# A change to a kernel

A Trainium2 kernel in raw Bass. Each change is traced through the code before it is run; then its result is given, and at the end why.

## The inputs

From the reference program:

~~~python
D_MODEL = 1024
BATCH = 1
SEQ = 1024
DEPTH = 2
DEC_BATCH = 8
DEC_SEQ = 4
PAST_LEN = 512
PAGE_SIZE = 128
MIX_W = D_MODEL
A_W = MIX_W // 2
B_W = MIX_W // 2
C_W = MIX_W // 2
ATT_W = MIX_W // 2
CHUNK = 128
A_GROUPS = A_W // CHUNK
A_GROUP_W = A_W // A_GROUPS
CONV_W = 3
POOL_WINDOWS = (2, 4, 8, 16)
C_GROUPS = len(POOL_WINDOWS)
C_GROUP_W = C_W // C_GROUPS
POOL_HIST = max(POOL_WINDOWS) - 1
HEAD_DIM = 64
N_HEADS = ATT_W // HEAD_DIM
IDX_HEADS = 8
IDX_DIM = 64
TOPK_MAX = 256
Q_BLOCK = 128
ROPE_THETA = 500000.0
D_FF = ((8 * D_MODEL // 3 + 127) // 128) * 128
N_EVEN = (DEPTH + 1) // 2
N_ODD = DEPTH // 2
ALPHA = (2.0 * DEPTH) ** 0.25
BETA = (8.0 * DEPTH) ** -0.25
LN_EPS = 1e-5
ATT_SCALE = HEAD_DIM ** -0.5
E_U = 0
E_V = E_U + A_W
E_B = E_V + A_W
E_C = E_B + B_W
E_H = E_C + B_W
EVEN_COLS = E_H + B_W
O_P = 0
O_Q = O_P + C_W
O_K = O_Q + ATT_W
O_V = O_K + ATT_W
O_QI = O_V + ATT_W
O_KI = O_QI + IDX_HEADS * IDX_DIM
O_WI = O_KI + IDX_DIM
~~~

The reference program's inputs, by name, type and shape:

~~~text
x_prompt: float32 [1, 1024, 1024]
x_sample: float32 [8, 4, 1024]
state_b_conv: float32 [1, 8, 2, 512]
state_c_pool: float32 [1, 8, 15, 512]
cache_k: float32 [1, 40, 128, 8, 64]
cache_v: float32 [1, 40, 128, 8, 64]
cache_kidx: float32 [1, 40, 128, 64]
state_ffn_conv: float32 [2, 8, 2, 5632]
page_table: int32 [8, 4]
w_in_even: float32 [1, 1024, 2560]
a_ln_g: float32 [1, 512]
a_ln_b: float32 [1, 512]
a_ws: float32 [1, 4, 128, 128]
a_bs: float32 [1, 4, 128]
b_conv_w: float32 [1, 3, 512]
w_out_even: float32 [1, 1024, 1024]
w_in_odd: float32 [1, 1024, 2632]
c_w: float32 [1, 4, 128, 128]
c_scale: float32 [1, 512]
w_out_odd: float32 [1, 1024, 1024]
ln_mix_g: float32 [2, 1024]
ln_mix_b: float32 [2, 1024]
ffn_w_up: float32 [2, 1024, 5632]
ffn_conv_w: float32 [2, 3, 5632]
ffn_conv_b: float32 [2, 5632]
ffn_w_down: float32 [2, 2816, 1024]
ln_ffn_g: float32 [2, 1024]
ln_ffn_b: float32 [2, 1024]
~~~

## The kernel

This version passes the check below. Parts that the changes do not touch are left out, as marked.

~~~python
from contextlib import ExitStack
import concourse.bass as bass
from concourse import mybir
ALU = mybir.AluOpType
ACT = mybir.ActivationFunctionType
AXX = mybir.AxisListType.X
F32 = mybir.dt.float32
F32R = mybir.dt.float32r
BF16 = mybir.dt.bfloat16
I32 = mybir.dt.int32
U32 = mybir.dt.uint32
U16 = mybir.dt.uint16
I8 = mybir.dt.int8
P = 128
NP = 1024
SEQS, DEC = 8, 4
NS = SEQS * DEC
NT = NP + NS
# ... lines 19 to 22 left out
HEADS, HD = 8, 64
# ... lines 24 to 29 left out
EXTW = HIST + NP + SEQS * (HIST + DEC)
# ... lines 31 to 43 left out
GA, GB = 0, 1
HALF = 512
WID = (HALF, NT - HALF)
COL = (slice(0, HALF), slice(HALF, NT))
BC = WID[1] // 2
EXTG = (HIST + HALF, HIST + HALF + SEQS * (HIST + DEC))
PEXG = (PH + HALF, PH + HALF + SEQS * (PH + DEC))
# ... lines 51 to 58 left out
F1A = I1B + 22
O1B = F1A + FFN_SLABS
# ... lines 61 to 63 left out
PASSES = (F0A, F0B, F1A, F1B)
# ... lines 65 to 70 left out
GROUP_OF = ([None] * 20 + [GA] * KD + [GB] * KD + [GA] * FFN_SLABS + [GB] * BLOCK0 + [GA] * 22 + [GB] * (FFN_SLABS - BLOCK0)
            + [GA] * KD + [GB] * 22 + [GA] * FFN_SLABS + [GB] * (KD + FFN_SLABS))
# ... lines 73 to 80 left out
NORM_GROUP = (GA, GB, GA, GB, GA, GA, GB, GB)
# ... lines 82 to 92 left out
S_DOTS, S_FIRST = 4, 20
S_ROUNDS = dict(zip(range(F1A + S_DOTS + 3, F1A + S_FIRST - 1), [2] + [1] * 8 + [2] * 3))
B_FIRST, B_PERIOD = 74, 4
TOPA = dict(zip(range(I1A + 16, F0C + 26), [2] * 32))
TOP45 = dict(zip(list(range(F1A + 2, F1A + 7)) + list(range(F1A + 10, F1A + 42)),
# ... lines 98 to 103 left out
STEPS67 = dict(enumerate([(F1A + m, 1) for m in range(10, 36)] + [(F1A + m, end) for m in (36, 37) for end in range(2)]
                         + [(F1A + m, 1) for m in (38, 39, 40)] + [(F1A + 41, 0)] + [(F1A + m, 1) for m in range(41, 53)]
                         + [(F1A + 53, 0)]))
# ... lines 107 to 110 left out
def units_at(n, end):
    if F0C <= n < O1A:
        p, first, begins, x0, x1 = 2 * (n - F0C) + end, 0, [A_FIRST + A_PERIOD * r for r in range(16)], 6, 9
    elif F1A <= n < O1B:
        p, first, x0, x1 = 2 * (n - F1A) + end, 32, 5, 7
# ... lines 116 to 122 left out
def dots_at(n, end):
# ... lines 124 to 129 left out
    if I1B + 19 <= n < F1A + DOTS67:
        return [24 + 2 * (n - I1B - 19)]
    if F1A + DOTS67 <= n < F1A + DOTS67 + 8:
        return [32 + 2 * (n - F1A - DOTS67)]
    return []
QUAD = SEQS // 2
def sample_at(n):
    a = n - F1A - S_FIRST
    return ([g for g in range(2) if a == (QUAD + 2, 2 * SEQS - QUAD - 1)[g]], [a - SEQS] if SEQS <= a < 2 * SEQS else [],
            [a] if 0 <= a < SEQS else [], [g for g in range(2) if a == QUAD * g + QUAD - 1])
def kept_at(n):
    a = n - F1A - S_FIRST
# ... lines 142 to 147 left out
FAR = -1.0e30
def build(nc, io):
    with ExitStack() as ctx:
        def sem(name):
            return ctx.enter_context(nc.semaphore(name))
# ... lines 153 to 160 left out
        def fixed(name, shape, dt):
            t = at(name, shape, dt, top[0])
            top[0] += size(shape, dt)
            return t
        def region(start, *tensors):
            out = []
            for name, shape, dt in tensors:
                out.append(at(name, shape, dt, start))
                start += size(shape, dt)
            return out, start
        x_off = top[0]
        XH = fixed("XH", [P, KD, NT], F32R)
        xl_off = top[0]
        XL = fixed("XL", [P, KD, NT], F32R)
        XLF = at("XLF", [P, KD, NT], F32, xl_off)
        z_off = top[0]
        Z = fixed("Z", [P, KD, NT], F32)
        ring = top[0]
        top[0] += 3 * 8192
        RAW = [at(f"RAW{s}", [P, KD, P], F32, ring + 8192 * s) for s in range(3)]
        WL = [at(f"WL{s}", [P, KD, P], F32R, ring + 8192 * s) for s in range(3)]
        WH = [at(f"WH{s}", [P, KD, P], F32R, ring + 8192 * s + 4096) for s in range(3)]
        ident = fixed("ident", [P, P], F32)
        onesd = fixed("onesd", [P, P], F32)
# ... lines 185 to 190 stand in the diff
        G = top[0]
        END = nc.sbuf_usable_end
        ROW = NT * 4
        def piece(base, m):
            return base + m * ROW + HALF * 4
        T6 = G + 16 * ROW
        W6 = (EXTW * 4 + 31) // 32 * 32
        PAREA = T6 + 6 * W6
        MH = at("MH", [P, KD, NT], F32R, G)
        ML = at("ML", [P, KD, NT], F32R, G + 8 * ROW)
        gv = [at(f"gv{j}", [P, NT], F32, G + j * ROW) for j in range(2)]
        (lng, lnb), _ = region(G + 8 * ROW, ("lng", [P, 512], F32), ("lnb", [P, 512], F32))
        U = at("U", [P, 4, NT], F32, z_off)
        vtok = at("vtok", [P, 8, 512], F32, z_off + 4 * ROW)
        cf = at("cf", [P, NT], F32, T6)
        bext = at("bext", [P, EXTW], F32, T6 + W6)
        bcv = at("bcv", [P, CW], F32, T6 + 2 * W6)
        (vst, vmv, vrs, bh, bd), _ = region(T6 + 3 * W6, ("vst", [P, 9, 6], F32), ("vmv", [P, 9, 2], F32),
                                        ("vrs", [P, 9], F32), ("bh", [P, 4, SEQS, 2], F32), ("bd", [NS, 4, NS], F32))
        (vtoks, wsT, bsb, bw), pend = region(
# ... lines 211 to 220 left out
        (HH0, HL0), h_end = region(H, ("HH0", [P, NB, WID[1]], F32R), ("HL0", [P, NB, WID[1]], F32R))
# ... lines 222 to 225 left out
        (fpar0, fhist, fst, carry0, hfB), fend = region(
            h_end, ("fpar0", [P, 2 * FC, 4], F32), ("fhist", [P, 2 * FC, SEQS, 2], F32), ("fst", [P, 2 * FC, 18], F32),
            ("carry0", [P, 2 * FC, 2], F32), ("hfB", [P, WID[1]], F32))
        (peA0, peA1, peA2, RQ0, RQ1, cw0, icnt, RCA, RSA, qfA0, qfA1, shA, wiA), e = region(
            H, *[(f"peA{j}", [P, PEXG[0]], F32) for j in range(3)], ("RQ0", [P, 4 * P], F32), ("RQ1", [P, 4 * P], F32),
            ("cw0", [P, 4, P], F32), ("icnt", [P, 4, 16], F32), ("RCA", [P, HALF], F32), ("RSA", [P, HALF], F32),
            ("qfA0", [P, HALF], F32), ("qfA1", [P, HALF], F32), ("shA", [P, HALF], F32), ("wiA", [HEADS, HALF], F32))
# ... lines 233 to 242 left out
        (QB_, QIB_), T0 = region(H, ("QB_", [P, 4, WID[1]], F32), ("QIB_", [P, 4, WID[1]], F32))
# ... lines 244 to 246 left out
        (RCB, RSB, qfB0, qfB1, shB, phist, pst, peB2), e = region(
            r0_off + 2 * NP * 4, ("RCB", [P, WID[1]], F32), ("RSB", [P, WID[1]], F32), ("qfB0", [P, WID[1]], F32),
            ("qfB1", [P, WID[1]], F32), ("shB", [P, WID[1]], F32), ("phist", [P, 4, SEQS, PH], F32), ("pst", [P, 4, 9, PH], F32),
            ("peB2", [P, PEXG[1]], F32))
        assert e <= q_end, (e, q_end)
        wiB = at("wiB", [HEADS, WID[1]], F32, back)
# ... lines 253 to 255 left out
        Q_ = (QA_, QB_)
        QI_ = (QIA_, QIB_)
        pext = ((peA0, peA1, peA2), (peB0, peB1, peB2))
        spill = [at(f"spill{j}", [P, WID[1]], F32, piece(z_off, j)) for j in range(2)]
        pooledS = [at(f"pooledS{j}", [P, WID[1]], F32, piece(z_off, 2 + j)) for j in range(2)]
# ... lines 261 to 276 left out
        (QIs, hsum, cmask, wrow), e = region(
            piece(x_off, 4), ("QIs", [P, SEQS, NS], F32), ("hsum", [P, 2, NS], F32), ("cmask", [NS, NS], F32),
# ... lines 279 to 282 left out
        assert e <= piece(z_off, 7) + WID[1] * 4
# ... lines 284 to 298 left out
        QBs = [at(f"QBs{c}", [P, SEQS * NS], F32, piece(z_off, 5 + c // 2) + c % 2 * SEQS * NS * 4) for c in range(4)]
        PRB = at("PRB", [P, NP], F32, T0 - 4 * WID[1] * 4)
        PTB = at("PTB", [P, 8, P], F32, T0 - 4 * WID[1] * 4 + NP * 4)
        PRB2 = at("PRB2", [P, NP], F32, r0_off)
        PTB2 = at("PTB2", [P, 8, P], F32, G + 16384 + 2048 + 4 * ROW)
        pooledB = at("pooledB", [P, 4, WID[1]], F32, T0)
        cw1 = at("cw1", [P, 4, P], F32, T0 + 4 * WID[1] * 4)
        assert T0 + 4 * WID[1] * 4 + 4 * P * 4 <= r0_off
        def norm_scratch(q, offs):
            names = ("zs", "zq", "sqa", "sqb")
            return [at(f"{x}{q}", [P, WID[NORM_GROUP[q]]], F32, o) for x, o in zip(names, offs)]
        def in_line(start, w=WID[1]):
            return [start + j * w * 4 for j in range(4)]
        LNS = [norm_scratch(q, offs) for q, offs in enumerate((
            in_line(T6), in_line(T6 + 4 * WID[1] * 4), in_line(T6 + 4 * WID[1] * 4), in_line(back), in_line(T0, HALF),
# ... lines 314 to 332 left out
        def spans(gr, bank):
            if gr == GA:
                return [(PS[:, bank, 0:HALF], slice(0, HALF))]
            return [(PS[:, bank + c, 0:BC], slice(c * BC, (c + 1) * BC)) for c in range(2)]
        def wide(gr, bank):
            return PS[:, bank, 0:HALF] if gr == GA else PS[:, bank:bank + 2, 0:BC]
        def chunks(n):
            if GROUP_OF[n] is None:
                return [(bank_set(n % 2)[:, c, :], slice(c * TW, (c + 1) * TW)) for c in range(TC)]
# ... lines 342 to 368 left out
        wis = nc.dram_tensor("wi_rows", (SEQS, HEADS, DEC), F32, kind="Internal").ap()
        xb_rows = nc.dram_tensor("xb_rows", (P, KD, WID[1]), F32, kind="Internal").ap()
        pooled_rows = nc.dram_tensor("pooled_rows", (P, 4, WID[1]), F32, kind="Internal").ap()
# ... lines 372 to 384 left out
        z_pre, sq_done, zs_done, zq_done = (sem(n) for n in ("z_input", "z_squared", "z_summed", "squares_summed"))
        ln_mean, ln_sq, ln_m, ln_var, ln_sd, ln_rstd, ln_diag, ln_mb, ln_rb, ln_a, ln_sub, ln_d, ln_z = (
            sem("ln_" + n) for n in ("mean", "meansq", "mean_kept", "var", "dev", "rstd", "diagonals", "mean_spread",
                                     "rstd_spread", "mean_copied", "centred", "scaled", "out"))
        gated = sem("ffn_gated")
        fpar_in, ext_hist, tap, conv_done, st_done, silu_done, hmul, h_hi, h_lo = (
            sem("ffn_" + n) for n in ("params_in", "history", "tap", "conv", "state", "silu", "hidden", "hidden_high", "hidden_rest"))
        edge_zero = sem("ffn_edge_cleared")
        out_done = sem("outputs_written")
        fst_out = sem("ffn_state_written")
        rope_in, l1_in, cw_in, phist_in, phist_set, pwin, pooled, pst_set, pst_out = (
            sem(n) for n in ("rope_tables_in", "l1_params_in", "c_weights_in", "pool_history_in", "pool_history_set",
                             "pool_window", "pooled", "pool_state_set", "pool_state_written"))
        za_set, xb_set, zb_in, pooled_in = (
            sem(n) for n in ("residual_a_set", "residual_b_set", "residual_b_in", "pooled_b_in"))
        xb_out = [sem("residual_b_out0"), sem("residual_b_out1")]
        pooled_out = [sem("pooled_b_out0"), sem("pooled_b_out1")]
        sv_kept, sv_turned = sem("sa_values_kept"), sem("sa_values_turned")
        weighted = sem("i_weighted")
        pool_zero = sem("pool_edge_cleared")
# ... lines 405 to 412 stand in the diff
        dot_mm, dot_relu, sc_acc, sc_barred, top_, mb_set, mb_early = (
# ... lines 414 to 420 stand in the diff
            sem("pa_" + n) for n in ("logits", "max", "exp", "rsum", "probs", "turned", "probs_turned", "values", "high", "rest"))
        kv_out = sem("kv_written")
        block = ctx.enter_context(nc.Block())
        def wait_emptied(eng, n):
            eng.wait_ge(evac_done[n % 2], n // 2 + 2)
        def three(ap):
            return ap.rearrange("p (c t) -> p c t", c=TC)
        def sample_cols(row, first, width, n, prompt=HALF):
            a = first + prompt
            return row[:, a:a + SEQS * width].rearrange("p (s w) -> p s w", s=SEQS)[:, :, width - n:width]
        def parts(row, hist=0):
            return [row[:, hist:hist + 2 * TW].rearrange("p (c t) -> p c t", c=2),
                    row[:, hist + 2 * TW:hist + NP],
                    sample_cols(row, hist, hist + DEC, DEC, NP)]
        def bank_parts(j):
            bank = bank_set(j)
            return [bank[:, 0:2, :], bank[:, 2, 0:NP - 2 * TW],
                    bank[:, 2, NP - 2 * TW:TW].rearrange("p (s q) -> p s q", s=SEQS)]
        def group_parts(row, gr, hist):
            if gr == GA:
                return [row[:, hist:hist + HALF]]
            return [row[:, hist:hist + BC], row[:, hist + BC:hist + HALF], sample_cols(row, hist, hist + DEC, DEC)]
# ... lines 443 to 452 left out
        def ffn_place(pz):
            if pz == 2:
                return (extA0, extA1), (cvA0, cvA1), hfA, lambda q: HHA[q][:, :], lambda q: HLA[q][:, :]
            w = WID[pz % 2]
# ... lines 457 to 466 left out
        def _(sp):
# ... lines 468 to 478 left out
            for dst, name in ((lng[:, :], "lng"), (lnb[:, :], "lnb"), (wsT[:, :, :], "wsT"), (bd[:, :, :], "bd"),
                              (bsb[:, :, :], "bsb"), (bw[:, :, :], "bw"), (bh[:, :, :, :], "bh"), (lnp[:, :, :, :], "lnp")):
                sp.dma_start(dst, io[name]).then_inc(mix_in, 16)
# ... lines 482 to 498 left out
            for n in range(3, STEPS):
                load_slab(n)
                if I1B + 16 <= n < I1B + 22:
                    if n == I1B + 16:
                        sp.wait_ge(pt_in, 16)
# ... lines 504 to 506 left out
                if F1A + 3 <= n < F1A + 5:
                    for j in range(2):
                        sp.wait_ge(pooled_out[j], 32)
                    index_pages(n - F1A + 3)
                if n == F1A + S_FIRST - 2:
# ... lines 512 to 514 left out
                if n == F1A + S_FIRST - 1:
                    key_pages(1)
                a = n - 3 - F1A - S_FIRST
# ... lines 518 to 524 left out
        def _(pe):
# ... lines 526 to 618 left out
            def weights_turn(gr):
# ... lines 620 to 625 left out
                for t in range(4):
                    mm = pe.transpose(PS[:, bank, t * HEADS:(t + 1) * HEADS], wiT[gr][0:HEADS, t * P:(t + 1) * P],
                                      ident[0:HEADS, 0:HEADS])
# ... lines 629 to 635 left out
            def values_turn_b(v):
                f, bank = 30 + 2 * v, 4 + 2 * (v % 2)
                row = qf[GB][v % 2]
# ... lines 639 to 645 left out
                pe.transpose(PS[0:NS, bank + 1, 0:P], row[:, HALF:WID[1]], ident[:, :]).then_inc(turned, 1)
            def sample_dots(s):
                o = PS[32 * (s % 4):32 * (s % 4) + 32, :, :]
                pe.matmul(o[:, 1, :], QIs[:, s, :], kix[s][:, :], start=True, stop=True)
                pe.matmul(o[:, 3, 0:NS], QIs[:, s, :], KI[:, NP:NT], start=True, stop=True).then_inc(sdot, 1)
            def sample_sums():
                pe.wait_ge(sconst_in, 48)
                pe.wait_ge(srelu, 2)
                for half, cols in ((1, slice(0, PAST)), (3, slice(PAST, SK))):
                    for g in range(2):
                        mm = pe.matmul(PS[0:NS, half, 0:cols.stop - cols.start], hsum[:, g, :], rab[g][:, cols],
                                       start=(g == 0), stop=(g == 1))
                mm.then_inc(ssum, 1)
            def dots(t):
# ... lines 660 to 662 left out
                if t == 0:
                    pe.wait_ge(roped, 7)
                if t == 16:
                    pe.wait_ge(roped, 20)
# ... lines 667 to 671 left out
                for a in range(0, n, 512):
                    w = min(512, n - a)
                    for j in range(2):
                        half = slice(64 * j, 64 * j + 64)
                        mm = pe.matmul(dots_of(t + j)[:, a:a + w], QI_[b // 4][half, t % 8 // 2, q0:q0 + P], KI[half, a:a + w],
# ... lines 677 to 679 left out
            def sample_logits(s):
                g, x = s // QUAD, s % QUAD
                if s == 0:
                    pe.wait_ge(qb_set, 8)
                    pe.wait_ge(sb_set, 2)
                    pe.wait_ge(rep_in, 16 * SEQS)
# ... lines 686 to 690 left out
                for cols in (slice(0, PAST), slice(PAST, SK)):
                    for c in range(4):
                        keys = pages_of(s)[:, c, HALF:2 * HALF] if cols.start == 0 else K[:, c, NP:NT]
                        mm = pe.matmul(both[32 * c:32 * c + 32, cols], QBs[c][:, at0:at0 + 32], keys, start=(x == 0), stop=False)
                mm.then_inc(slg, 1)
                if x == QUAD - 1:
                    for cols in (slice(0, PAST), slice(PAST, SK)):
# ... lines 698 to 725 left out
            def logits(es):
# ... lines 727 to 729 left out
                if e == 32:
                    pe.wait_ge(roped, 28)
                    pe.wait_ge(sexp, 2)
                    pe.wait_ge(ste, 4)
                if e == 0:
                    pe.wait_ge(roped, 15)
# ... lines 736 to 739 left out
                for a in range(0, n, 512):
                    w = min(512, n - a)
                    for x in es:
                        half, c = slice(64 * (x % 2), 64 * (x % 2) + 64), x % 8 // 2
                        mm = pe.matmul(logits_of(x)[:, a:a + w], Q_[b // 4][half, c, q0:q0 + P], K[half, c, a:a + w],
# ... lines 745 to 790 left out
            def beside(n, end):
# ... lines 792 to 799 left out
                if (n, end) == (I1B + 10, 0):
                    weights_turn(GB)
# ... lines 802 to 804 left out
                if (n, end) == (F1A + S_DOTS, 1):
                    pe.wait_ge(qib_set, 8)
# ... lines 807 to 809 left out
                if (n, end) == (F1A + S_DOTS + 1, 1):
# ... lines 811 to 813 left out
                if (n, end) == (F1A + S_DOTS + 2, 1):
# ... lines 815 to 866 left out
            for gr in (GA, GB):
# ... lines 868 to 877 left out
            odd(GB)
            ffn(2, ffn_blocks(2))
            for g in range(4):
                c_mixed(g, GB)
            for m in range(KD):
                slab(O1B + m, rows_of(XH, GB), rows_of(XL, GB), order=[4, 5, 6, 7, 0, 1, 2, 3],
# ... lines 884 to 890 left out
        def _(act):
# ... lines 892 to 904 left out
            act.dma_start(ptab[:, :], io["ptab"]).then_inc(pt_in, 16)
# ... lines 906 to 980 left out
            def hidden_high(pz, q, c):
# ... lines 982 to 985 left out
                act.activation(hh(q), hf[:, 0:WID[pz % 2]], ACT.Copy).then_inc(h_hi, 1)
            def ffn(pz, q_norm, blocks):
# ... lines 988 to 995 left out
                if pz == 2:
                    act.wait_ge(roped, 28)
# ... lines 998 to 1001 left out
                for n, nb, c0 in blocks:
                    if n == F0C:
                        act.wait_ge(cmm, 4)
                        act.wait_ge(roped, 15)
# ... lines 1006 to 1009 left out
                    for q in range(nb):
                        c = c0 + q
                        for j in range(2):
# ... lines 1013 to 1016 left out
                            if s >= F1A + DOTS67:
# ... lines 1018 to 1023 left out
                            for dst, src_ in zip(group_parts(ext[j], gr, HIST), slot_parts(s)):
                                ins = act.activation(dst, src_, ACT.Copy)
# ... lines 1026 to 1043 left out
                    for m in range(KD):
                        beside(n + m, 0)
                        ahead(n + m)
                        if n + m >= F1A + DOTS67:
# ... lines 1048 to 1053 left out
                    if gr == GB and c0 + nb == FC:
# ... lines 1055 to 1069 left out
            def signs_of(k):
                if k == 0:
                    act.wait_ge(sc_barred, 6)
                    act.wait_ge(sdot, SEQS)
# ... lines 1074 to 1106 left out
            def sample_out(g):
                act.wait_ge(sv_turned, g + 1)
                for h in range(HEADS):
                    half, c = slice(64 * (h % 2), 64 * (h % 2) + 64), h // 2
                    act.activation(atts[half, c, 16 * g:16 * g + 16].rearrange("p (s q) -> p s q", s=4),
                                   sample_bank(g)[half, 0:P].rearrange("p (s r) -> p s r", s=4)[:, :, DEC * h:DEC * h + DEC],
# ... lines 1113 to 1126 left out
            def turned_probs(e):
# ... lines 1128 to 1133 left out
                dst = turned_probs_of(e)
                for bank, a in (((5, 0),) if e < 32 else ((1, 0), (3, 4))):
                    z = min(a + 4, b + 1)
                    ins = act.activation(dst[:, a:z, :], PS[:, bank, 0:(z - a) * P].rearrange("p (t q) -> p t q", q=P), ACT.Copy)
# ... lines 1138 to 1150 left out
            def beside(n, end):
# ... lines 1152 to 1163 left out
                if end and n < F1A + DOTS67:
# ... lines 1165 to 1167 left out
                if end:
# ... lines 1169 to 1171 left out
                    done, back = kept_at(n)
                    for g in done:
# ... lines 1174 to 1188 left out
                if n == F1A + S_FIRST + 18 and end:
# ... lines 1190 to 1192 left out
                if n == F1A + 10 and end:
# ... lines 1194 to 1197 left out
                if n == F1A + 55 and end:
# ... lines 1199 to 1201 left out
                    act.dma_start(Z[:, :, COL[GB]], xb_rows).then_inc(zb_in, 16)
                if n == F1A + B_FIRST // 2 + 32 and end:
# ... lines 1204 to 1206 left out
            def copied(n, i, scale=1.0):
                gr = GROUP_OF[n]
                act.wait_ge(mm_done, n + 1)
                act.activation(by_bank(qf[gr][i % 2][:, 0:WID[gr]], gr), slot(n), ACT.Copy, scale=scale).then_inc(evac_done[n % 2], 1)
# ... lines 1211 to 1213 left out
            def in1(gr):
                for i in range(22):
# ... lines 1216 to 1218 left out
                    if i == 1:
                        act.wait_ge(mm_done, n + 1)
                        act.activation(by_bank(wiT[gr][:, :], gr), slot(n, HEADS), ACT.Copy).then_inc(evac_done[n % 2], 1)
                        if gr == GB:
                            wait_emptied(act, n)
                            act.dma_start(wis.rearrange("s h q -> h s q"),
                                          wiB[:, HALF:WID[GB]].rearrange("p (s q) -> p s q", s=SEQS)).then_inc(wi_out, 16)
                    elif i < I_V:
                        if gr == GB and i == 0:
                            act.wait_ge(ln_d, KD * 4)
                        if i:
                            act.wait_ge(roped, 13 * gr + max(i, 3))
                        copied(n, i, HD ** -0.5 if i >= I_Q else 1.0)
                    elif i < I_P:
                        v = i - I_V
                        if v < 2:
                            act.wait_ge(roped, 13 * gr + i)
# ... lines 1236 to 1238 left out
                    else:
# ... lines 1240 to 1247 left out
                        for dst, src_ in zip(group_parts(row, gr, PH), slot_parts(n)):
                            ins = act.activation(dst, src_, ACT.Copy)
                        ins.then_inc(evac_done[n % 2], 1)
                    if gr == GB:
# ... lines 1252 to 1266 left out
                if gr == GB:
# ... lines 1268 to 1286 left out
            for g in range(2):
                for x in range(QUAD):
                    act.dma_start(rep[:, g, :].rearrange("p (c s r) -> p c s r", c=4, s=QUAD)[:, :, x, :],
                                  io["rep"][:, QUAD * g + x, :].rearrange("p (c r) -> p c r", c=4)).then_inc(rep_in, 16)
# ... lines 1291 to 1294 left out
            tables(GB)
            in1(GB)
            act.wait_ge(mm_done, F1A)
            act.dma_start(iota[:, :], io["iota"]).then_inc(sconst_in, 16)
            act.dma_start(cmask[:, :], io["cmask"]).then_inc(sconst_in, 16)
            act.dma_start(hsum[:, :, :], io["hsum"]).then_inc(sconst_in, 16)
# ... lines 1301 to 1304 left out
            for g in range(4):
                c_kept(g, GB)
# ... lines 1307 to 1310 left out
            norm_mean(6)
            norm_deviation(6)
            for m in range(KD):
                norm_out(6, m)
            ffn(3, 7, ffn_blocks(3))
            norm_mean(7)
            norm_deviation(7)
            for m in range(KD):
                norm_out(7, m)
            act.wait_ge(pst_out, 16)
            act.wait_ge(out_done, 16 * (2 + KD))
            act.wait_ge(fst_out, 32)
        @block.gpsimd
        def _(pool):
            def split_rest(n):
                if n < STEPS:
                    kc = DEPTH_OF[n]
                    pool.wait_ge(w_hi, n + 1)
                    for k in range(0, kc, LOW_PIECE):
                        rows = slice(k, k + LOW_PIECE)
                        pool.tensor_tensor(WL[n % 3][:, rows, :], RAW[n % 3][:, rows, :], WH[n % 3][:, rows, :].bitcast(F32),
# ... lines 1332 to 1337 stand in the diff
            split_rest(2)
            pool.wait_ge(mix_in, 128)
            pool.affine_select(out=wsT[:, :, :], in_=wsT[:, :, :], pattern=[[0, 4], [1, P]], compare_op=ALU.is_ge,
                               fill=0.0, base=0, channel_multiplier=-1).then_inc(masked, 1)
            pool.affine_select(out=bd[:, :, :], in_=bd[:, :, :], pattern=[[0, 4], [1, NS]], compare_op=ALU.is_ge,
                               fill=0.0, base=0, channel_multiplier=-1).then_inc(masked, 1)
            for n in range(3, 12):
                split_rest(n)
            for jj in range(4):
                n = 8 + 3 * jj
                pool.wait_ge(bconv, jj + 1)
                pool.tensor_copy(sample_cols(bext, HIST, HIST + DEC, HIST + DEC, NP)[:, :, 0:HIST],
                                 bh[:, jj, :, :]).then_inc(bhist, 1)
                if jj:
                    split_rest(n + 3)
                split_rest(n + 4)
                wait_emptied(pool, n + 1)
                pool.tensor_copy(bst[:, jj, 0:2], bext[:, NP:NP + 2])
                pool.tensor_copy(bst[:, jj, 2:18].rearrange("p (s q) -> p s q", s=SEQS),
                                 sample_cols(bext, HIST, HIST + DEC, 2, NP)).then_inc(bstd, 1)
                split_rest(n + 5)
# ... lines 1359 to 1363 left out
                if m == 0:
                    pool.wait_ge(ln_a, q + 1)
                    pool.wait_ge(sq_done, KD * (q + 1))
                    pool.wait_ge(zs_done, 7 * (q + 1))
                z = zrow(m, gr)
                pool.tensor_tensor(z, z, LNS[q][3][:, :], ALU.subtract).then_inc(ln_sub, 1)
            def score(t):
                b, h = 2 + t // 8, t % 8
                sc, r_ = SC[b], products(t)
                pool.wait_ge(weighted, t + 1)
                if t == 16:
                    pool.wait_ge(ln_sub, KD * 5)
                    pool.wait_ge(ln_rb, 5)
                if h == 0:
                    pool.tensor_copy(sc, r_).then_inc(sc_acc, 1)
                else:
                    pool.wait_ge(sc_acc, t)
                    pool.tensor_tensor(sc, sc, r_, ALU.add).then_inc(sc_acc, 1)
                if h == 7:
                    pool.wait_ge(sc_acc, t + 1)
# ... lines 1384 to 1394 stand in the diff
                    for t in dots_at(n, 0):
                        score(t)
                        score(t + 1)
                    for q in NORM_PLAIN:
                        for m in centred_rows(q, n):
                            norm_centred(q, m)
            def projection(first):
                for m in range(KD):
                    beside(first + m, 0)
                    ahead(first + m)
                    beside(first + m, 1)
            def ffn(pz, blocks):
                layer, gr = pz // 2, pz % 2
                ext = ffn_place(pz)[0]
                carry = (carry0, carry1)[layer]
                if gr == GA:
                    if pz == 0:
                        pool.wait_ge(mm_done, F0A)
                    else:
                        pool.wait_ge(roped, 28)
# ... lines 1415 to 1422 left out
                for n, nb, c0 in blocks:
                    for x in range(2 * nb):
# ... lines 1425 to 1429 left out
                        if gr == GB:
# ... lines 1431 to 1434 left out
                            pool.tensor_copy(sample_cols(ext[j], HIST, HIST + DEC, HIST + DEC)[:, :, 0:HIST],
# ... lines 1436 to 1439 left out
                        else:
                            pool.tensor_copy(fst[:, local, 0:2], ext[j][:, HALF:HALF + HIST])
                            pool.tensor_copy(fst[:, local, 2:18].rearrange("p (s q) -> p s q", s=SEQS),
                                             sample_cols(ext[j], HIST, HIST + DEC, 2)).then_inc(st_done, 1)
# ... lines 1444 to 1448 left out
            def in1(gr):
                for i in range(22):
# ... lines 1451 to 1453 left out
                    if gr == GA and i == 5:
                        pool.memset(MB01[:, :], 0.0).then_inc(mb_early, 1)
                        pool.wait_ge(mb_early, 1)
                        for a in (0, 2 * P):
                            ins = pool.affine_select(out=MB01[:, a:a + P], in_=MB01[:, a:a + P], pattern=[[-1, P]],
                                                     compare_op=ALU.is_ge, fill=FAR, base=0, channel_multiplier=1)
# ... lines 1460 to 1464 left out
                    if gr == GB and 3 <= i < 3 + KD:
# ... lines 1466 to 1470 left out
                        pool.tensor_tensor(spill[m % 2][:, :], XH[:, m, COL[GB]].bitcast(F32), XL[:, m, COL[GB]].bitcast(F32),
                                           ALU.add).then_inc(xb_set, 1)
                    if i >= I_P:
# ... lines 1474 to 1481 left out
                        if gr == GB:
                            pool.wait_ge(pool_zero, 2)
                            pool.wait_ge(phist_in, 16)
                            pool.wait_ge(pooled, 4 + g)
                            pool.wait_ge(pst_set, 4 + g)
                            pool.tensor_copy(row[:, 0:PH], carryP[:, g, :])
                            pool.tensor_copy(sample_cols(row, PH, PH + DEC, PH + DEC)[:, :, 0:PH],
                                             phist[:, g, :, :]).then_inc(phist_set, 1)
                        wait_emptied(pool, n)
                        if gr == GA:
                            pool.tensor_copy(carryP[:, g, :], row[:, HALF:HALF + PH]).then_inc(pst_set, 1)
                        else:
                            pool.wait_ge(phist_set, g + 1)
                            pool.tensor_copy(pst[:, g, 0, :], row[:, HALF:HALF + PH])
                            pool.tensor_copy(pst[:, g, 1:9, :], sample_cols(row, PH, PH + DEC, PH)).then_inc(pst_set, 1)
                    beside(n, 1)
            projection(O0[0])
            projection(O0[1])
            ffn(0, ffn_blocks(0))
            ffn(1, ffn_blocks(1)[0:1])
            in1(GA)
            ffn(1, ffn_blocks(1)[1:])
# ... lines 1504 to 1510 stand in the diff
                norm_centred(6, m)
            ffn(3, ffn_blocks(3))
            for m in range(KD):
                norm_centred(7, m)
        @block.vector
        def _(dve):
            dve.memset(seed[:, 0:1], 0.0).then_inc(evac_done[0], 1)
            dve.memset(seed[:, 1:2], 0.0).then_inc(evac_done[1], 1)
            dve.memset(seed[:, 2:3], 0.0).then_inc(conv_done, 2)
            dve.memset(seed[:, 3:4], 0.0).then_inc(bconv, 1)
            dve.memset(seed[:, 4:5], 0.0).then_inc(turn_evac, 2)
            dve.memset(seed[:, 5:6], 0.0).then_inc(roped, 2)
            dve.memset(seed[:, 6:7], 0.0).then_inc(st_done, 2)
            for k in range(KD):
                dve.wait_ge(x_hi, k + 1)
                dve.tensor_tensor(XL[:, k, :], Z[:, k, :], XH[:, k, :].bitcast(F32), ALU.subtract).then_inc(x_lo, 1)
            for v in range(4):
                cols = slice(v * P, (v + 1) * P)
                for part in range(3):
                    f = 3 * v + part
# ... lines 1531 to 1565 left out
            def mixed(f):
# ... lines 1567 to 1576 left out
                dve.tensor_tensor(o, turn_bank(f)[:, 0:NS].rearrange("p (s q) -> p s q", s=SEQS),
                                  bsb[:, g, None, 0:DEC].to_broadcast([P, SEQS, DEC]), ALU.add).then_inc(turn_evac, 1)
# ... lines 1579 to 1593 left out
            def other_taps(row, out, w, taps_w, tap_sem, value, done):
                dve.scalar_tensor_tensor(out, row[:, 0:w], taps_w[0], out, ALU.mult, ALU.add).then_inc(tap_sem, 1)
                dve.wait_ge(tap_sem, value)
                dve.scalar_tensor_tensor(out, row[:, 1:1 + w], taps_w[1], out, ALU.mult, ALU.add).then_inc(done, 1)
            for jj in range(4):
# ... lines 1599 to 1602 left out
                for dst, src_, c in zip(parts(bext, HIST), bank_parts((n + 1) % 2), parts(cf)):
                    ins = dve.tensor_tensor(dst, src_, c, ALU.mult)
# ... lines 1605 to 1615 left out
                conv_parts = [bcv[:, 0:2 * TW].rearrange("p (c t) -> p c t", c=2), bcv[:, 2 * TW:NP],
                              sample_cols(bcv, 0, HIST + DEC, DEC, NP)]
                for dst, src_, c in zip(parts(cf), bank_parts(n % 2), conv_parts):
                    ins = dve.tensor_tensor(dst, src_, c, ALU.mult)
# ... lines 1620 to 1689 left out
            def hidden_rest(pz, q, c):
                hf, hh, hl = ffn_place(pz)[2:5]
                dve.wait_ge(h_hi, FC * pz + c + 1)
                if pz == 1 and c == BLOCKS[0]:
                    dve.wait_ge(roped, 15)
# ... lines 1695 to 1698 left out
                dve.tensor_tensor(hl(q), hf[:, 0:WID[pz % 2]], hh(q).bitcast(F32), ALU.subtract).then_inc(h_lo, 1)
            def hidden(pz, c):
# ... lines 1701 to 1713 left out
                if pz % 2 == GB:
                    dve.tensor_tensor(hf[:, HALF:WID[GB]].rearrange("p (s q) -> p s q", s=SEQS),
                                      sample_cols(cv[0], 0, HIST + DEC, DEC), sample_cols(cv[1], 0, HIST + DEC, DEC), ALU.mult)
                dve.tensor_tensor(hf[:, 0:HALF], cv[0][:, 0:HALF], cv[1][:, 0:HALF], ALU.mult).then_inc(hmul, 1)
            def ffn(pz, q_norm, blocks):
# ... lines 1719 to 1725 left out
                for n, nb, c0 in blocks:
                    for q in range(nb):
                        c = c0 + q
                        for j in range(2):
# ... lines 1730 to 1733 left out
                            if gr == GB:
# ... lines 1735 to 1738 left out
                            if gr == GB:
# ... lines 1740 to 1761 left out
            def rotate(gr, i, dst):
# ... lines 1763 to 1765 left out
                dve.wait_ge(roped, r + 2)
                wait_emptied(dve, I1[gr] + i)
                dve.tensor_tensor(dst, x, RC[gr][:, :], ALU.mult).then_inc(rcos, 1)
# ... lines 1769 to 1773 left out
                dve.tensor_tensor(dst, dst, shuffled[:, :], ALU.add).then_inc(roped, 1)
            windows = [0]
            def pool_windows(gr, g):
# ... lines 1777 to 1794 left out
                if gr == GA:
                    dst = pooledA[g]
                    dve.scalar_tensor_tensor(dst[:, 16:HALF], a[:, PH + 16:PH + HALF], 1.0 / w, row[:, PH + 16:PH + HALF],
# ... lines 1798 to 1801 left out
                    dve.tensor_tensor(dst[:, 0:16], a[:, PH:PH + 16], row[:, PH:PH + 16], ALU.subtract).then_inc(pooled, 1)
                else:
                    dst = pooledS[g % 2]
                    dve.scalar_tensor_tensor(dst[:, HALF:WID[GB]].rearrange("p (s q) -> p s q", s=SEQS),
                                             sample_cols(a, PH, PH + DEC, DEC), 1.0 / w, sample_cols(row, PH, PH + DEC, DEC),
                                             ALU.mult, ALU.subtract)
                    dve.scalar_tensor_tensor(dst[:, 0:HALF], a[:, PH:PH + HALF], 1.0 / w, row[:, PH:PH + HALF],
# ... lines 1809 to 1816 left out
                        rotate(gr, i, QI_[gr][:, i - I_QI, :])
                    elif I_K <= i < I_Q:
                        rotate(gr, i, K[:, i - I_K, COL[gr]])
                    elif I_Q <= i < I_V:
                        rotate(gr, i, Q_[gr][:, i - I_Q, :])
                    elif i >= I_P:
                        pool_windows(gr, i - I_P)
                    beside(n, 1)
            def weights_kept(gr):
                f, bank = (24, 4) if gr == GA else (29, 7)
                dve.wait_ge(turned, f + 1)
                dve.tensor_copy(wtok[:, 4 * gr:4 * gr + 4, :],
                                PS[:, bank, 0:4 * HEADS].rearrange("p (t h) -> p t h", t=4)).then_inc(turn_evac, 1)
            def values_kept_a(v):
                dve.wait_ge(turned, 26 + v)
                dve.tensor_copy(VT[:, 0:4, v * P:(v + 1) * P],
                                PS[:, 4 + v % 2, :].rearrange("p (b c) -> p b c", b=4)).then_inc(turn_evac, 1)
            def values_kept_b(v):
                cols, bank = slice(v * P, (v + 1) * P), 4 + 2 * (v % 2)
                dve.wait_ge(turned, 32 + 2 * v)
                if v == 0:
# ... lines 1838 to 1848 stand in the diff
                dve.tensor_scalar(rab[g][:, 0:PAST], PS[:, 1, :], 0.0, wrow[:, g:g + 1], ALU.max, ALU.mult)
                dve.tensor_scalar(rab[g][:, PAST:SK], PS[:, 3, 0:NS], 0.0, wrow[:, g:g + 1], ALU.max, ALU.mult).then_inc(srelu, 1)
            def sample_scores():
                dve.wait_ge(ssum, 1)
                dve.wait_ge(sconst_in, 48)
                dve.tensor_copy(ssc[:, 0:PAST], PS[0:NS, 1, :]).then_inc(ssc_set, 1)
                dve.tensor_tensor(ssc[:, PAST:SK], PS[0:NS, 3, 0:NS], cmask[:, :], ALU.add).then_inc(ssc_set, 1)
                dve.wait_ge(ssc_set, 2)
            def sample_round(r):
                dve.max(s8[:, :], ssc[:, :]).then_inc(stop_, 1)
                dve.wait_ge(stop_, 2 * r + 1)
                dve.match_replace(ssc[:, :], s8[:, :], ssc[:, :], TAKEN).then_inc(stop_, 1)
                dve.wait_ge(stop_, 2 * r + 2)
            def sample_bias():
                dve.max(s8[:, :], ssc[:, :]).then_inc(sidx_set, 1)
                dve.wait_ge(sidx_set, 1)
                dve.max_index(sidx[:, :], s8[:, :], ssc[:, :]).then_inc(sidx_set, 1)
                dve.wait_ge(sidx_set, 2)
                dve.tensor_copy(sidf[:, :], sidx[:, 0:1]).then_inc(sidx_set, 1)
                dve.wait_ge(sidx_set, 3)
# ... lines 1869 to 1898 left out
            def threshold(k):
# ... lines 1900 to 1912 left out
                if k == 0:
                    dve.tensor_tensor(both(TA), both(CNT), both(KK0), ALU.is_ge).then_inc(small, 1)
# ... lines 1915 to 1919 left out
                elif bits:
                    dve.tensor_tensor(raw(HIT), both(CNT), both(KK), ALU.is_ge).then_inc(small, 1)
# ... lines 1922 to 1930 left out
                elif k == 32:
                    dve.tensor_scalar(both(TAU), both(SO), -1.0, None, ALU.mult).then_inc(small, 1)
                    settled()
                    dve.scalar_tensor_tensor(both(TAU), both(TAU), TINY, both(TAU), ALU.is_ge, ALU.mult).then_inc(small, 1)
# ... lines 1935 to 1937 left out
                    for x, b in enumerate(blocks):
                        for slot, op in ((ABOVE, ALU.is_gt), (LEAST, ALU.is_ge)):
# ... lines 1940 to 2005 left out
                dve.tensor_tensor(XL[:, 4 + c, b * P:(b + 1) * P], attended_bank(p),
                                  XH[:, 4 + c, b * P:(b + 1) * P].bitcast(F32), ALU.subtract).then_inc(ao_lo, 1)
            def c_rest(g, gr):
                bank = 4 + g if gr == GA else (4, 6)[g % 2]
                dve.wait_ge(c_hi, 4 * gr + g + 1)
                dve.wait_ge(l1_in, 32)
                dve.scalar_tensor_tensor(by_bank(XL[:, g, COL[gr]], gr), wide(gr, bank), csc[:, g:g + 1],
                                         by_bank(XH[:, g, COL[gr]].bitcast(F32), gr), ALU.mult, ALU.subtract).then_inc(cevac, 1)
            taken, rounds = [0], [0]
            def beside(n, end):
                i = n - I1A
                if (i, end) == (5, 0):
                    weights_kept(GA)
                if I_V < i <= I_V + 4 and not end:
                    values_kept_a(i - I_V - 1)
                if (n, end) == (F0C + 1, 0):
                    for g in range(4):
                        c_rest(g, GA)
                if (n, end) == (I1B + 10, 1):
                    weights_kept(GB)
# ... lines 2026 to 2043 stand in the diff
                if (n, end) == (F1A + S_FIRST - 1, 0):
                    sample_bias()
                _, now, _, taken_now, _, _, _, _, out = units_at(n, end)
                if out:
                    att_rest(out[0])
                for e in now:
                    row_max(e)
                for e in taken_now:
                    row_recip(e)
                if end:
                    for g in sample_at(n)[3]:
                        sample_max(g)
                        sample_recip(g)
                    for q in NORM_PLAIN:
                        if n == NORM_END[q] + 1:
                            norm_stats(q)
                        for m in centred_rows(q, n, 1):
                            norm_scaled(q, m)
                        for m in centred_rows(q, n, 3):
                            if q not in NORM_FINAL:
                                norm_rest(q, m)
                    if n == F1A + S_FIRST + 18:
# ... lines 2066 to 2082 left out
            in1(GB)
            ffn(2, 5, ffn_blocks(2))
            for g in range(4):
                c_rest(g, GB)
# ... lines 2087 to 2094 left out
def kernel(**inputs):
# ... lines 2096 to 2115 left out
    for jj in range(4):
        for base in (1536, 2048, 1024):
            even.append(cols(we, base + jj * P, P))
# ... lines 2119 to 2121 left out
    wi[:, :HEADS] = cols(wo, 2624, HEADS)
    odd = [cols(wo, 0, 512), cols(wo, 1536, 512), cols(wo, 512, 512), cols(wo, 1024, 512), cols(wo, 2048, 512), ki, ki, wi]
    def ffn_slabs(layer):
        up, down = a["ffn_w_up"][layer], a["ffn_w_down"][layer]
        out, c = [], 0
        for nb in BLOCKS:
            both = [cols(up, half * FC * P + (c + q) * P, P) for q in range(nb) for half in (0, 1)]
# ... lines 2129 to 2139 left out
    for s in range(SEQS):
        bd[DEC * s:DEC * s + DEC, :, DEC * s:DEC * s + DEC] = ws[:, :DEC, :DEC].transpose(2, 0, 1)
# ... lines 2142 to 2150 left out
    pos = np.concatenate([np.arange(NP), np.tile(PAST + np.arange(DEC), SEQS)]).astype(f32)
# ... lines 2152 to 2159 left out
    rep = np.zeros((NS, SEQS, HEADS, DEC), f32)
    hsum = np.zeros((4, HEADS, DEC, 2, SEQS, DEC), f32)
    cmask = np.full((SEQS, DEC, SEQS, DEC), BARRED, f32)
    for s in range(SEQS):
        for q in range(DEC):
            rep[DEC * s + q, s, :, q] = 1.0
# ... lines 2166 to 2205 left out
    return (C(yp.reshape(1, NP, D)), C(ys.reshape(SEQS, DEC, D)), C(r["o_av"].reshape(1, SEQS, DEC, 512)),
            C(b[:2].reshape(1, 1, 2, 512)), C(b[2:].reshape(1, SEQS, 2, 512)),
            C(c[:1].reshape(1, 1, PH, 512)), C(c[1:].reshape(1, SEQS, PH, 512)),
            C(kp.reshape(1, 1, NP, HEADS, HD)), C(vp.reshape(1, 1, NP, HEADS, HD)), C(kip.reshape(1, 1, NP, IDX)),
            C(ks.reshape(1, SEQS, DEC, HEADS, HD)), C(r["o_vs"].reshape(1, SEQS, DEC, HEADS, HD)),
            C(kis.reshape(1, SEQS, DEC, IDX)),
            C(f[:, :2].reshape(2, 1, 2, 2 * FC * P)), C(f[:, 2:].reshape(2, SEQS, 2, 2 * FC * P)))
~~~

## The check

Each version is built for the chip and then run in the instruction-level simulator with its race detector on. The run must end, and the outputs must be finite and agree with the reference within bounds. A version can fail by a data race, a semaphore race, a deadlock, NaN or inf, wrong values, a read of memory that it has not written, or a refusal by the build. The simulator fills memory that was never written with NaN and refuses most reads of bytes that still belong to an earlier tile. The race detector takes semaphore waits and drains, with what follows from them, as order. Queue order serves between TensorE's matmuls and transposes, except in the row-tile case below; on another engine it does not order a compute instruction's write after an earlier compute instruction's read, whatever the distance. It also counts as data races, when nothing orders them, two engines on one PSUM bank and 32-partition quadrant, reads included; two matmuls from different row tiles of one tiling mode into one bank and quadrant; and two Pool instructions in which different Q7 cores both read or both write the same 16 partitions, the cores being counted from each operand's start partition. A wait on an engine's compute instruction covers its earlier compute instructions. Most reads of SBUF or PSUM bytes last written under another tensor's name are refused, padding included.

## Change 1, to the kernel above

~~~diff
--- before.py
+++ after.py
@@ -185,6 +185,7 @@
         lnp = fixed("lnp", [P, 4, 2, KD], F32)
         epst = fixed("epst", [P, 1], F32)
         seed = fixed("seed", [P, 7], F32)
+        own_half = fixed("own_half", [P, 2], F32)
         ptab = fixed("ptab", [1, SEQS * PAGES], I32)
         stats = fixed("stats", [P, 3, 8], F32)
         wtok = fixed("wtok", [P, 9, HEADS], F32)
@@ -405,8 +406,8 @@
         shuf, shufs, rcos, roped = (sem(n) for n in ("rope_partner", "rope_sine", "rope_cosine", "rope_done"))
         cmm, c_hi, cevac = sem("c_multiplied"), sem("c_high"), sem("c_rest")
         wi_out, wi_in = sem("wi_rows_out"), sem("wi_rows_in")
-        sconst_in, rep_in, qib_zero, qib_set, pt_in = (
-            sem(n) for n in ("sample_consts_in", "sample_rows_in", "qib_cleared", "qib_set", "page_table_in"))
+        sconst_in, rep_in, qib_set, pt_in, halves = (
+            sem(n) for n in ("sample_consts_in", "sample_rows_in", "qib_set", "page_table_in", "own_halves"))
         kix_in = sem("index_pages_in")
         sdot, srelu, ssum, ssc_set, stop_, sidx_set, sb_set = (
             sem("s_" + n) for n in ("dots", "relu", "head_sums", "scores", "top", "last", "bias"))
@@ -414,7 +415,7 @@
             sem("i_" + n) for n in ("dots", "relu", "scores", "barred", "top", "bias", "causal_bias"))
         counted, proposed, small, placed = (sem("t_" + n) for n in ("counted", "proposed", "settled", "places"))
         page_in = [sem("pages_in0"), sem("pages_in1")]
-        qb_zero, qb_set = sem("qb_cleared"), sem("qb_set")
+        qb_set = sem("qb_set")
         slg, sbiased, smax, sexp, ssump, snorm, stp, ste, spv, satt = (
             sem("sa_" + n) for n in ("logits", "biased", "max", "exp", "rsum", "probs", "turned", "probs_turned", "values", "out"))
         lg, amax, aexp, asum, anorm, atp, ate, apv, ao_hi, ao_lo = (
@@ -1332,6 +1333,13 @@
                                            ALU.subtract).then_inc(w_lo, 1)
             pool.memset(onesd[:, :], 1.0 / D)
             pool.memset(epst[:, :], EPS)
+            pool.memset(own_half[:, :], 1.0).then_inc(halves, 1)
+            pool.wait_ge(halves, 1)
+            pool.affine_select(out=own_half[:, 0:1], in_=own_half[:, 0:1], pattern=[[0, 1]], compare_op=ALU.is_ge,
+                               fill=0.0, base=63, channel_multiplier=-1).then_inc(halves, 1)
+            pool.affine_select(out=own_half[:, 1:2], in_=own_half[:, 1:2], pattern=[[0, 1]], compare_op=ALU.is_ge,
+                               fill=0.0, base=-64, channel_multiplier=1).then_inc(halves, 1)
+            pool.wait_ge(halves, 3)
             pool.memset(bext[:, 0:HIST], 0.0).then_inc(bstd, 1)
             split_rest(0)
             split_rest(1)
@@ -1384,11 +1392,19 @@
                     diag = sc[:, b * P:(b + 1) * P]
                     pool.affine_select(out=diag, in_=diag, pattern=[[-1, P]], compare_op=ALU.is_ge,
                                        fill=BARRED, base=0, channel_multiplier=1).then_inc(sc_barred, 1)
+            def blocked(dst, src, done):
+                for h in range(HEADS):
+                    pool.tensor_scalar(dst(h), src[:, h // 2, HALF:WID[GB]].rearrange("p (s q) -> p s q", s=SEQS),
+                                       own_half[:, h % 2:h % 2 + 1], None, ALU.mult).then_inc(done, 1)
             def beside(n, end):
+                if (n, end) == (F1A + S_DOTS - 1, 0):
+                    pool.wait_ge(roped, 28)
+                    blocked(lambda h: QIs[:, :, DEC * h:DEC * h + DEC], QIB_, qib_set)
+                if (n, end) == (F1A + S_DOTS + 8, 0):
+                    pool.wait_ge(sdot, SEQS)
+                    blocked(lambda h: QBs[h // 2][:, :].rearrange("p (s r) -> p s r", s=SEQS)[
+                        :, :, DEC * (h % 2):DEC * (h % 2) + DEC], QB_, qb_set)
                 if (n, end) == (F1A + S_DOTS + 3, 0):
-                    pool.wait_ge(sdot, SEQS)
-                    for c in range(4):
-                        pool.memset(QBs[c][:, :], 0.0).then_inc(qb_zero, 1)
                     pool.iota(place16[:, :], [[-1, NP]], base=NP, channel_multiplier=0,
                               allow_small_or_imprecise_dtypes=True).then_inc(placed, 1)
                 if end:
@@ -1504,7 +1520,6 @@
             projection(O1A)
             in1(GB)
             pool.wait_ge(mm_done, F1A)
-            pool.memset(QIs[:, :, :], 0.0).then_inc(qib_zero, 1)
             ffn(2, ffn_blocks(2))
             projection(O1B)
             for m in range(KD):
@@ -1838,11 +1853,6 @@
                     dve.wait_ge(wi_out, 16)
                 dve.tensor_copy(VT[:, 4:8, cols], PS[:, bank, :].rearrange("p (b c) -> p b c", b=4)).then_inc(turn_evac, 1)
                 dve.tensor_copy(VS[:, cols], PS[0:NS, bank + 1, 0:P]).then_inc(turn_evac, 1)
-            def blocked(dst, src, cleared, count, done):
-                dve.wait_ge(cleared, count)
-                for h in range(HEADS):
-                    half = slice(64 * (h % 2), 64 * (h % 2) + 64)
-                    dve.tensor_copy(dst(half, h), src[half, h // 2, HALF:WID[GB]].rearrange("p (s q) -> p s q", s=SEQS)).then_inc(done, 1)
             def sample_relu(g):
                 dve.wait_ge(wi_in, 32)
                 dve.wait_ge(sdot, 4 * (g + 1))
@@ -2026,18 +2036,12 @@
                 if end:
                     for v in value_row_at(n):
                         values_kept_b(v)
-                if (n, end) == (F1A + 1, 0):
-                    dve.wait_ge(roped, 28)
-                    blocked(lambda half, h: QIs[half, :, DEC * h:DEC * h + DEC], QIB_, qib_zero, 1, qib_set)
                 if (n, end) == (F1A + S_DOTS + 1, 0):
                     sample_relu(0)
                 if (n, end) == (F1A + S_DOTS + 2, 0):
                     sample_relu(1)
                 if (n, end) == (F1A + S_DOTS + 3, 0):
                     sample_scores()
-                if (n, end) == (F1A + S_DOTS + 4, 0):
-                    blocked(lambda half, h: QBs[h // 2][half, :].rearrange("p (s r) -> p s r", s=SEQS)[
-                        :, :, DEC * (h % 2):DEC * (h % 2) + DEC], QB_, qb_zero, 4, qb_set)
                 for u in range(S_ROUNDS.get(n, 0) if end else 0):
                     sample_round(rounds[0])
                     rounds[0] += 1
~~~

### Trace

1. Hunks in order.
 - `own_half = fixed("own_half", [P, 2], F32)`: new resident SBUF buffer. Everything that `fixed` allocates after it, and `G`, moves up.
 - Semaphore tuple: `qib_zero` goes, `halves` comes.
 - `qb_zero` goes, `qb_set` stays.
 - Pool setup: memset of `own_half`, two `affine_select` on its columns, and waits for `halves` 1 and 3.
 - Pool gets `blocked`, with `tensor_scalar` into `QIs` (counting `qib_set`) at `(F1A + 3, 0)` and into `QBs` (counting `qb_set`) at `(F1A + 12, 0)`. The four `memset(QBs[c][:, :], 0.0)` at `F1A + 7` go, and the `iota` stays.
 - Pool: `memset(QIs[:, :, :], 0.0)` after `wait_ge(mm_done, F1A)` goes.
 - Vector: the definition of `blocked` and both its calls go.

2. Space. `own_half` holds 8 bytes per partition, perhaps rounded up by `size`, whose lines are left out. The total up to `END` cannot be formed, and the growth is small. Nothing printed shows the limit being crossed.

3. The mask. `memset(own_half[:, :], 1.0)` raises `halves` to 1, and the wait for 1 orders the selects after it. Column 0 keeps the value where 63 - p >= 0, which is p = 0..63; p = 64 gives -1 and is filled with 0. Column 1 keeps it where p - 64 >= 0, which is p = 64..127. The two selects touch different columns and both start at partition 0, so core k serves partitions 16k..16k+15 in each. The wait for 3 can only be met once both are complete. Only these increments touch `halves`. The mask is written under its own name before any read.

4. Operands of `tensor_scalar`. The source `src[:, h // 2, HALF:WID[GB]]` is 544 - 512 = 32 columns, viewed as [P, 8, 4]. For `QIs`, the destination `QIs[:, :, 4h:4h+4]` is also [P, 8, 4]. The scalar is a [P, 1] fp32 column. Everything is in SBUF, so the rule that GpSimd cannot touch PSUM is not involved. All operands start at partition 0. Nothing illegal appears.

5. Coverage of `QIs`, whose shape is [P, SEQS, NS] = [128, 8, 32]. h = 0 writes columns 0..3 of each s, with source row 0 times mask column 0. h = 3 writes columns 12..15, with source row 1 times mask column 1. h = 7 writes columns 28..31. Eight heads of four columns make 32, so every column of every s is written on all 128 partitions. The half that does not belong to the head gets value times 0.0, which is zero for a finite source. Is the removed clear missed here? No: each byte the old memset cleared now receives a product.

6. Order around `QIs`. The readers are `sample_dots`, and PE waits `pe.wait_ge(qib_set, 8)` at `(F1A + S_DOTS, 1)`. Eight Pool increments raise `qib_set` to 8, and they come at step F1A + 3, one step before. The bytes lie from `piece(x_off, 4)`; the retained `pool.wait_ge(mm_done, F1A)` precedes `ffn(2, ...)`, so it still stands before the writes. The source `QIB_` is finished by `pool.wait_ge(roped, 28)`. Vector supplies `roped`, and no new Vector wait on Pool was added, so no cycle comes from that. The scratch that overlays `QIB_`, such as `PRB`, starts at `T0 - 4 * WID[1] * 4`, which is exactly the start of `QIB_`. Pool now reads those bytes two steps later than Vector did, but before `qib_set` reaches 8, and the PE dots that read `QIB_` follow that. The first write of `PRB` stands in left-out lines.

7. Coverage of `QBs`. Each is `[P, SEQS*NS]` = [128, 256]. The destination is `QBs[h // 2][:, :].rearrange("p (s r) -> p s r", s=SEQS)`, so r = 256 / 8 = 32. The columns written are `DEC * (h % 2)` to `+ DEC`.
 - h = 0: `QBs[0]`, columns 0..3 of each s.
 - h = 1: `QBs[0]`, columns 4..7 of each s.
 - h = 3: `QBs[1]`, columns 4..7.
 - h = 6 and 7: `QBs[3]`, columns 0..3 and 4..7.
 Each tensor therefore gets 8 of the 32 columns per s, or 64 of 256. Unlike in step 5, columns 8..31 of every s receive nothing. The old code filled them with `pool.memset(QBs[c][:, :], 0.0)`, which is removed.

8. Are columns 8..31 read? `sample_logits` takes `QBs[c][:, at0:at0 + 32]` as the stationary operand, writing `both[32 * c:32 * c + 32, cols]` with `start=(x == 0)`. The line that sets `at0` is left out, but its value does not matter: the written columns repeat with period 32 and are 8 wide, so any window of 32 consecutive columns holds at most 8 written ones and 24 not written by `blocked`. For instance a window at 0 has 0..7 written and 8..31 not; a window at 200 spans 200..231, with only 224..231 written. The accumulation over x = 0..3, with 4 sequences of 8 rows filling 32 output rows, explains why the zeros were needed: each sequence must add zero to the other sequences' rows.

9. Could other printed code write those bytes under the name `QBs`? `QBs` appears in its definition, in `sample_logits` and in the Pool call. Its address is `piece(z_off, 5 + c // 2) + c % 2 * 1024`, which lies over group-B columns of `Z` rows 5 and 6. Those bytes were written earlier under other names: `dve`-side and Pool residual and norm work on `Z`, and `act.dma_start(Z[:, :, COL[GB]], xb_rows)` later restores `Z`. So the gap columns hold bytes of another tensor, or bytes never written if no earlier tensor reached one. The check refuses either read.

10. Does the wait let the read happen? `pe.wait_ge(qb_set, 8)` is met by the eight `tensor_scalar` increments, so PE goes on and reads the window. The Pool call at F1A + 12 waits for `sdot` 8, which PE's `sample_dots` gives; `sample_logits` comes at F1A + 20 by `S_FIRST`. Pool does not wait there for anything after `qb_set`, so no deadlock intervenes in the printed lines.

11. Removed Vector waits. `wait_ge(qib_zero, 1)`, `wait_ge(qb_zero, 4)` and the wait for `roped` 28 go from that queue. `sample_relu` keeps its waits for `wi_in` 32 and `sdot`, and `sdot` follows from `qib_set`. Whether some left-out Vector access leaned on the `qb_zero` wait cannot be told. Pool's own load at step F1A + 12 is sixteen-odd small instructions and only costs time.

12. Weighing. The mask and `QIs` hold up. The `QBs` clear did more than zero the opposite half: it also provided 24 zero columns per sequence, and the mask multiply replaces only the first duty. The first matmul of `sample_logits(0)` reads columns that nothing wrote under that name, on every schedule. Wrong logits or NaN would be later effects of the same read. A possible race through a lost Vector wait ranks below it. The forecast is a refused read of another tensor's bytes.

Verdict before the run: it reads memory that it has not written, or goes out of bounds (chance of passing: 3 in 100).

### Result

The version read memory that it had not written, or went out of bounds.

~~~text
RuntimeError: Attempt to read data for sbuf tensor QBs0_216 (id: 173) accessed memory that's potentially conflicting with
  - kix3_203 (line 155, 
~~~

## Trying a fix

Steps 7 to 9 found it: the refused QBs0_216 bytes still count as kix3_203's, and the message is cut after line 155. The clear must return, ordered before `blocked`. At F1A + 7 it also restores the `sdot` wait that the `iota` into `place16` lost.

~~~diff
--- before.py
+++ after.py
@@ -416,5 +416,5 @@
         counted, proposed, small, placed = (sem("t_" + n) for n in ("counted", "proposed", "settled", "places"))
         page_in = [sem("pages_in0"), sem("pages_in1")]
-        qb_set = sem("qb_set")
+        qb_zero, qb_set = sem("qb_cleared"), sem("qb_set")
         slg, sbiased, smax, sexp, ssump, snorm, stp, ste, spv, satt = (
             sem("sa_" + n) for n in ("logits", "biased", "max", "exp", "rsum", "probs", "turned", "probs_turned", "values", "out"))
@@ -1402,8 +1402,11 @@
                     blocked(lambda h: QIs[:, :, DEC * h:DEC * h + DEC], QIB_, qib_set)
                 if (n, end) == (F1A + S_DOTS + 8, 0):
-                    pool.wait_ge(sdot, SEQS)
+                    pool.wait_ge(qb_zero, 4)
                     blocked(lambda h: QBs[h // 2][:, :].rearrange("p (s r) -> p s r", s=SEQS)[
                         :, :, DEC * (h % 2):DEC * (h % 2) + DEC], QB_, qb_set)
                 if (n, end) == (F1A + S_DOTS + 3, 0):
+                    pool.wait_ge(sdot, SEQS)
+                    for c in range(4):
+                        pool.memset(QBs[c][:, :], 0.0).then_inc(qb_zero, 1)
                     pool.iota(place16[:, :], [[-1, NP]], base=NP, channel_multiplier=0,
                               allow_small_or_imprecise_dtypes=True).then_inc(placed, 1)
~~~

The four memsets write all 256 columns of each `QBs` tensor, and `qb_zero` reaching 4 orders them before the eight products. PE's wait for `qb_set` 8 then covers both. The semaphore total equals that of the passing kernel. What remains is a hidden fault: a left-out Vector access that relied on the removed waits, or a later writer of `QB_`. Neither shows in the printed lines, so passing is likely. Chance of passing: 85 in 100.

The patched version passed the check.

The run confirms that the clear of `QBs`, waited for by `qb_zero` 4, lets the program end with right values; it was not run on a chip. This cures the fault and gives up the part of the change that dropped this clear and its semaphore; the Pool products stay. The whole clear was not the only cure: by the code, clearing columns 8..31 of every sequence before the wait that `sample_logits` makes would meet the rule too (not run). That `iota` needed the `sdot` wait is unproven: no run tested it alone, and the address of `place16` is left out.

## Why change 1 failed

The rule that decides is the check's own: most reads of bytes last written under another tensor's name are refused, and `sample_logits` reads 32 columns where the products fill 8. Before the change, the four memsets provided the other 24: they came after the wait for `sdot`, and the copies came after the wait for `qb_zero` 4. A chip would be harmed too, likely: stale bytes would be accumulated into other sequences' logit rows, by the code (not run).

The trace in hindsight. Steps 7 and 8 decided it. Step 9 is wrong in pointing at work on `Z` as the owner; the message names an index-page buffer whose definition is left out. Step 11 is false in "sixteen-odd small instructions": `blocked` issues 8. Its doubt about lost Vector waits is settled for the simulator: the patched version lacks them too and passes. Step 6 is too broad in "the PE dots that read `QIB_` follow that": `dots_at` places t = 24 at I1B + 19, and with `b = 2 + t // 8` as in `score` those dots read `QIB_` before F1A + 3. Steps 2 and 6 leaned partly on left-out lines. Step 1 notes that the `iota` stays, but no step remarks that its `sdot` wait moved to F1A + 12.

To carry over. When a clear is dropped because other writes, such as a multiply with a mask, are to take its place, count for each destination the columns those writes cover against those the reader takes: `QIs` was fully covered, `QBs` only a quarter.
